# A change to a kernel

A Trainium2 kernel in raw Bass. Each change is traced through the code before it is run; then its result is given, and at the end why.

## The inputs

From the reference program:

~~~python
D_MODEL = 1024
BATCH = 1
SEQ = 256
DEPTH = 2
GRID_W = 64
CTX_LEN = 256
N_MIXERS = 2
N_HEADS = 16
N_KV_HEADS = 4
HEAD_DIM = D_MODEL // N_HEADS
GROUP = N_HEADS // N_KV_HEADS
Q_DIM = N_HEADS * HEAD_DIM
KV_DIM = N_KV_HEADS * HEAD_DIM
WINDOW = 128
BLOCK = 128
ROPE_THETA = 10000.0
ROPE_QUARTER = HEAD_DIM // 4
CONV_WIDTH = 3
D_FF = 2816
N_MOD = 9
RMS_EPS = 1e-6
NEG_INF = -1e30
HALF_STEP = 0.5
DEPTH_2 = 1
HEAD_DIM_2 = 64
ROPE_DIM = HEAD_DIM_2 // 4
ROPE_THETA_2 = 500000.0
NORM_EPS = 1e-6
ATTN_SCALE = HEAD_DIM_2 ** -0.5
NSA_HEADS = 8
NSA_GROUPS = 2
NSA_REP = NSA_HEADS // NSA_GROUPS
CMP_LEN = 32
CMP_STRIDE = 16
CMP_HIDDEN = 256
SEL_BLOCK = 64
SEL_TOPN = 8
WINDOW_2 = 512
WIN_QBLOCK = 128
NSA_QCHUNK = 64
MOBA_HEADS = 8
MOBA_BLOCK = 256
MOBA_TOPK = 3
MOBA_QCHUNK = 16
PAD_MULT = 256
D_FF_2 = ((-(-8 * D_MODEL // 3)) + 255) // 256 * 256
PLE_DIM = 256
IN_COLS = sum(IN_SPLITS)
IN_CUTS = tuple(int(c) for c in np.cumsum(IN_SPLITS)[:-1])
def setup_inputs(seed=0):
    out = dict(first_inputs(seed))
    for name, value in second_inputs(seed + 1).items():
        if name != "x":
            out[name + "_2"] = value
    return out
def setup_inputs(seed=0):
    import zlib
    import numpy as np
    out = dict(_drawn_inputs(seed))
    spreads = {}
    factors = {'attn_sink': 8.0,
     'nsa_q_gain_2': 7.18,
     'nsa_kc_gain_2': 8.0,
     'nsa_ks_gain_2': 8.0,
     'nsa_kw_gain_2': 8.0,
     'nsa_pe_k_2': 8.0,
     'nsa_pe_v_2': 3.951,
     'moba_q_gain_2': 7.178,
     'moba_k_gain_2': 8.0,
     'g_ple_2': 3.98}
    for name, (base, spread) in spreads.items():
        noise = np.random.default_rng([zlib.crc32(name.encode()), seed]).standard_normal(out[name].shape)
        drawn = base * np.exp(spread * noise) if base else spread * noise
        out[name] = __import__('jax').numpy.asarray(drawn.astype(out[name].dtype))
    for name, factor in factors.items():
        out[name] = (out[name] * factor).astype(out[name].dtype)
    return out
~~~

## The kernel

This version passes the check below. Parts that the changes do not touch are left out, as marked.

~~~python
from collections import namedtuple
from contextlib import ExitStack
import concourse.bass as bass
from concourse import mybir
F32 = mybir.dt.float32
F32R = mybir.dt.float32r
I32 = mybir.dt.int32
ALU = mybir.AluOpType
ACT = mybir.ActivationFunctionType
P = 128
D = 1024
NC = D // P
S = 256
T2 = 2 * S
D_FF = 2816
FFN_HALVES = (12, 10)
assert sum(FFN_HALVES) * P == D_FF
N_MOD = 9
HD = 64
EPS = 1e-6
UNIT = 2048
NEG = -1e30
TWO_PI_HI = 6.28125
TWO_PI_MID = 0.0019350051879882812
# ... lines 25 to 35 stand in the diff
    units, first = [], {}
    def phase(name, n, elems, src=None, at=0):
        first[name] = len(units)
        for ul in range(n):
            units.append(Unit(name, ul, src or name, at + ul, elems))
# ... lines 41 to 66 left out
UNITS, FIRST = weight_units()
COUNT = {name: sum(u.phase == name for u in UNITS) for name in FIRST}
def phase_units(*names):
    return [u for name in names for u in range(FIRST[name], FIRST[name] + COUNT[name])]
# ... lines 71 to 78 stand in the diff
def sum_out(o):
    return 2 * o + 1
def sum_in(i):
    return 2 * i if i < 7 else i + 6
def build(nc, t, out, vec_at):
    pe, dve, act, sp, pool = nc.tensor, nc.vector, nc.scalar, nc.sync, nc.gpsimd
    mem = ExitStack()
    def sb(name, shape, dt=F32, stack=None):
        return (stack or mem).enter_context(nc.sbuf_tensor(name, list(shape), dt))
    def sem(name):
        return nc.alloc_semaphore(name)
# ... lines 90 to 93 left out
    ident, ones, head_ones, swap1 = (mats[:, j, :] for j in range(4))
# ... lines 95 to 97 left out
    x = sb("x", [P, NC, T2])
    gate_tmp = sb("gate_tmp", [P, 2, T2])
    prod = sb("prod", [P, 2, T2])
# ... lines 101 to 110 stand in the diff
    ps_g = mem.enter_context(nc.psum_tensor("ps_g", [P, 4, 512], F32))
    ps_s = mem.enter_context(nc.psum_tensor("ps_s", [P, 4, 512], F32))
    ring = [gate_tmp[:, 0, :], gate_tmp[:, 1, :], prod[:, 0, :], prod[:, 1, :]]
# ... lines 114 to 124 stand in the diff
    h2 = [sb(f"b2_h{j}", [P, NC, S], F32R, b2) for j in range(2)]
    qk = sb("qk", [P, 18, S], F32, b2)
    gates = sb("gates", [P, 2 * NC, S], F32, b2)
# ... lines 128 to 137 left out
    early2 = ExitStack()
    to_row = sb("to_row", [P, NT, 2 * NT], F32, early2)
    from_row = sb("from_row", [2 * NT, NT, P], F32, early2)
    gate_t = sb("gate_t", [24, S], F32, early2)
    hid_t = sb("hid_t", [30, 2, S], F32, early2)
# ... lines 143 to 160 stand in the diff
    kc_tmp = small[:, 184:199]
    yt = yf.rearrange("p (a n) -> p a n", n=S)
    v_cmp = flat[0:15, 1, 0:5, :, :].rearrange("p a b c -> p (a b c)")[:, 0:2 * HD]
    KC = slice(128, 143)
    merged = gate_tmp[:, 0, :].rearrange("p (m n) -> p m n", m=2)
# ... lines 166 to 168 left out
    def mod_at(layer, k):
        a = (layer * N_MOD + k) * NC
        return mod_sb[:, a:a + NC, :]
# ... lines 172 to 174 left out
    def compress_w(kv, jp):
        if kv == 1:
# ... lines 177 to 183 stand in the diff
           (1, 8, 5, 0.5, 1)]
    def tokens_of(u):
        f = int(UNITS[u].phase[2]) if UNITS[u].phase[2:3].isdigit() else None
        return T2 if f in (0, 1, 2) or UNITS[u].phase in ("conv_cu", "conv_b", "conv_out") else S
    Item = namedtuple("Item", "q k n mask sink neg_sink weight v tile half qt first last open close")
# ... lines 189 to 225 left out
    def attention_plan(items, hid, b, kept):
        closed, n = [], 0
        for it in items:
            closed.append(n)
            n += it.close
# ... lines 231 to 233 left out
    turned = [ps_g[:, 3, :], ps_s[:, 2, :], ps_s[:, 3, :]]
    consts_in = sem("consts_in")
    x_in = sem("x_in")
# ... lines 237 to 250 stand in the diff
    sums_done, var_made, std_made, rstd_made, spread = (
        sem(n) for n in ("sums_done", "var_made", "std_made", "rstd_made", "spread"))
    ab_made = sem("ab_made")
    n_mult, n_shift, n_shift_z, n_high, n_low = (
        sem(n) for n in ("n_mult", "n_shift", "n_shift_z", "n_high", "n_low"))
    o_scaled, o_mult, o_added = (sem(n) for n in ("o_scaled", "o_mult", "o_added"))
    conv_step = sem("conv_step")
    pads_made = sem("pads_made")
    rot_turned, rot_made, rot_step = sem("rot_turned"), sem("rot_made"), sem("rot_step")
    neg_made = sem("neg_made")
    i_scores, i_top, i_max, i_exp, i_total, i_sum, i_normed, i_turned, i_copied, i_out, i_half, i_kept, i_sink = (
        sem(n) for n in ("i_scores", "i_top", "i_max", "i_exp", "i_total", "i_sum", "i_normed", "i_turned", "i_copied",
                         "i_out", "i_half", "i_kept", "i_sink"))
    gn_hi, gn_lo = sem("gn_hi"), sem("gn_lo")
    flat_made = sem("flat_made")
    angle_step, sines_made = sem("angle_step"), sem("sines_made")
    br_logits, br_sig, br_turned, br_copied, br_made = (
        sem(n) for n in ("br_logits", "br_sig", "br_turned", "br_copied", "br_made"))
    r_square, r_summed, r_var, r_std, r_rows, r_spread, r_normed = (
        sem(n) for n in ("r_square", "r_summed", "r_var", "r_std", "r_rows", "r_spread", "r_normed"))
    r_swapped, r_cos, r_sin, r_rotated = (sem(n) for n in ("r_swapped", "r_cos", "r_sin", "r_rotated"))
    c_first, c_hidden, c_turned, c_hid_c, c_second = (
        sem(n) for n in ("c_first", "c_hidden", "c_turned", "c_hid_c", "c_second"))
    kc_copied, vc_copied, kc_squared, kc_summed, kc_var, kc_std, kc_step, kc_swapped, kc_made = (
        sem(n) for n in ("kc_copied", "vc_copied", "kc_squared", "kc_summed", "kc_var", "kc_std", "kc_step",
                         "kc_swapped", "kc_made"))
    merge_a, merge_sum, merge_hi, merge_lo = (sem(n) for n in ("merge_a", "merge_sum", "merge_hi", "merge_lo"))
    p_hi, p_lo = sem("p_hi"), sem("p_lo")
    pair_done, pair_mult, pair_added = sem("pair_done"), sem("pair_mult"), sem("pair_added")
# ... lines 280 to 312 stand in the diff
            sp.wait_ge(pair_added, pair + 1)
# ... lines 314 to 344 stand in the diff
            for j in range(nt):
                mm = pe.matmul(ps_s[:, 0, j:j + 1], ssum[:, j * P:(j + 1) * P], ones[:, 0:1], start=True, stop=True)
            mm.then_inc(sums_done, 1)
            pe.wait_ge(rstd_made, r + 1)
            for j in range(nt):
                mm = pe.matmul(ps_s[:, 1, j * P:(j + 1) * P], tok[:, 4 + j:5 + j].to_broadcast([P, P]), ident,
                               start=True, stop=True)
            mm.then_inc(spread, 1)
        def normed(i):
            return lambda k: pe.wait_ge(n_low, 8 * i + k + 1)
        def feature_unit(u, acts, kc, mt, T, ready=None):
# ... lines 356 to 359 left out
            for m in range(mt):
                for k in range(kc):
                    if ready is not None and m == 0:
                        ready(k)
                    for n, (wp, ap) in enumerate(PARTS):
                        mm = pe.matmul(ps_g[:, 2 * (u % 2) + m, 0:T], w[wp][:, k, m * P:(m + 1) * P],
                                       acts[ap][:, k, 0:T], start=(k == 0 and n == 0),
                                       stop=(k == kc - 1 and n == 2))
            mm.then_inc(unit_done, 1)
        def token_unit(u, acts, n_tiles):
# ... lines 370 to 372 left out
            for i in range(n_tiles):
                for k in range(NC):
                    for n, (wp, ap) in enumerate(PARTS):
                        mm = pe.matmul(ps_g[:, 2 * (u % 2) + i // 2, S * (i % 2):S * (i % 2) + S],
# ... lines 377 to 392 stand in the diff
            a = HALVED[FIRST[f"gu{f}a"]]
            feature_phase(f"dn{f}a", hid, n0, 1, T, lambda k: pe.wait_ge(half_lo, a + k + 1))
            feature_phase(f"gu{f}b", h, NC, 2, T)
            b = HALVED[FIRST[f"gu{f}b"]]
            feature_phase(f"dn{f}b", hid, n1, 1, T, lambda k: pe.wait_ge(half_lo, b + k + 1))
        def conv():
            feature_phase("conv_cu", h1, NC, 2, T2, normed(1))
            feature_phase("conv_b", h1, NC, 2, T2)
            b = HALVED[FIRST["conv_b"]]
            feature_phase("conv_out", hid1, NC, 2, T2, lambda k: pe.wait_ge(half_lo, b + k // 2 + 1))
# ... lines 403 to 408 left out
        def attention(a):
# ... lines 410 to 415 left out
            def turn_probs(i):
# ... lines 417 to 420 left out
                for k in range(-(-it.n // P)):
                    w = min(P, it.n - k * P)
                    mm = pe.transpose(turned[i % 3][0:w, k * P:(k + 1) * P],
                                      score_slots[i % 4][:, k * P:k * P + w], ident)
                mm.then_inc(i_turned, 1)
            def outputs(i):
# ... lines 427 to 432 left out
                for k in range(last):
                    mm = pe.matmul(ps_s[it.half * HD:(it.half + 1) * HD, a.closed[i] % 2, it.qt * P:(it.qt + 1) * P],
                                   it.v[k], prod[0:w, i % 2, k * P:(k + 1) * P],
                                   start=(it.first and k == 0), stop=(it.last and k == last - 1))
                mm.then_inc(i_out, 1)
# ... lines 438 to 444 left out
            pe.wait_ge(i_kept, a.kept + a.items[-1].tile + 1)
        def attn_layer():
# ... lines 447 to 453 stand in the diff
                if n == 0:
                    rotate1(0, q0, k_raw[:, :, 0:S])
                else:
# ... lines 457 to 463 stand in the diff
            pe.wait_ge(gn_lo, 1)
            for k in range(NC):
                for n, (wp, ap) in enumerate(PARTS):
                    mm = pe.matmul(ps_s[0:24, 2, 0:S], gn[wp][:, k * 24:(k + 1) * 24], h2[ap][:, k, :],
                                   start=(k == 0 and n == 0), stop=(k == NC - 1 and n == 2))
            mm.then_inc(br_logits, 1)
        def branch_turn():
            pe.wait_ge(br_sig, 1)
            for qt in range(2):
                mm = pe.transpose(ps_s[:, 3, qt * 24:(qt + 1) * 24], gate_t[:, qt * P:(qt + 1) * P], ident[0:24, 0:24])
            mm.then_inc(br_turned, 1)
        def sum_rows(pairs):
            for pair in pairs:
                pe.wait_ge(r_square, pair + 1)
                for j in (2 * pair, 2 * pair + 1):
                    mm = pe.matmul(ps_s[0:2 * NT, 0, 0:S], to_row[:, j, :],
# ... lines 480 to 482 left out
        def compress(kv):
# ... lines 484 to 486 left out
            for jp in range(16):
                mm = pe.matmul(ps_s[0:30, 1, 0:S], flat[:, kv, jp, :, :].rearrange("p g c -> p (g c)"),
                               compress_w(kv, jp), start=(jp == 0), stop=(jp == 15))
            mm.then_inc(c_first, 1)
        BANKS = (2, 3, 0)
        def spread_rows(pairs, normed_before):
# ... lines 493 to 495 left out
            for n, pair in enumerate(pairs):
                for j in (2 * pair, 2 * pair + 1):
                    mm = pe.matmul(ps_s[:, BANKS[n], S * (j % 2):S * (j % 2) + S], from_row[:, j, :], rows[:],
# ... lines 499 to 565 left out
        def up_phase():
            for u in phase_units("w_up"):
# ... lines 568 to 570 left out
                for m in range(2):
                    for src in range(2):
                        for k in range(4):
                            for n, (wp, ap) in enumerate(PARTS):
                                mm = pe.matmul(ps_g[:, 2 * (u % 2) + m, src * S:(src + 1) * S],
# ... lines 576 to 578 left out
        def ple():
# ... lines 580 to 585 left out
            for pair in range(NC // 2):
                for m in (2 * pair, 2 * pair + 1):
                    for k in range(2):
                        for n, (wp, ap) in enumerate(PARTS):
                            mm = pe.matmul(ps_g[:, pair, S * (m % 2):S * (m % 2) + S], w[wp][:, k, m * P:(m + 1) * P],
# ... lines 591 to 619 left out
        rstd(sum_in(7), S)
        ffn(4, 7, h2, hid2, S)
# ... lines 622 to 659 stand in the diff
                cols = slice(n * half, (n + 1) * half)
# ... lines 661 to 674 stand in the diff
            dve.tensor_scalar(tok[:, 0:nt], ps_s[:, 0, 0:nt], 1.0 / D, EPS, ALU.mult, ALU.add).then_inc(var_made, 1)
            dve.wait_ge(std_made, r + 1)
            dve.reciprocal(tok[:, 4:4 + nt], tok[:, 0:nt]).then_inc(rstd_made, 1)
            dve.wait_ge(spread, r + 1)
            return ps_s[:, 1, 0:T]
        def norm_in(i, h):
            if i < 6:
                layer, k, n, streams = IN[i]
                dve.scalar_tensor_tensor(ab[:, 0], mod_at(layer, k + 1), 1.0, g_at(layer, n),
                                         ALU.add, ALU.mult).then_inc(ab_made, 1)
            T = S * (IN[i][3] if i < 6 else 1)
            r = rstd(sum_in(i), T)
            def multiply(c):
                if c >= 4:
                    dve.wait_ge(n_low, 8 * i + c - 3)
                if i < 6:
                    ins = dve.tensor_tensor(ring[c % 4][:, 0:T], x[:, c, 0:T], r, ALU.mult)
                else:
                    ins = dve.scalar_tensor_tensor(ring[c % 4][:, 0:T], x[:, c, 0:T], vec(IN2[i], c), r,
# ... lines 694 to 704 left out
        def norm_out(o):
            layer, k, n, weight, streams = OUT[o]
            T = S * streams
# ... lines 708 to 710 left out
            def multiply(c):
                buf = ring[c % 4][:, 0:T]
                dve.wait_ge(o_scaled, 8 * sum(OUT[a][4] for a in range(o)) + streams * (c + 1))
                dve.tensor_tensor(buf, buf, r, ALU.mult).then_inc(o_mult, 1)
            multiply(0)
            for c in range(NC):
# ... lines 717 to 719 left out
                dve.tensor_tensor(x[:, c, 0:T], x[:, c, 0:T], ring[c % 4][:, 0:T], ALU.add).then_inc(o_added, 1)
            dve.wait_ge(o_added, 8 * o + 8)
        def turn_of(u, hid=None, keep_off=False):
            ph, ul = UNITS[u].phase, UNITS[u].ul
            T = tokens_of(u)
            j = u % 2
            if ph[:2] == "gu":
                dve.wait_ge(gate_made, GATED[u] + 1)
                if HALVED[u] >= 2:
                    dve.wait_ge(half_lo, HALVED[u] - 1)
                dve.tensor_tensor(prod[:, j, 0:T], gate_tmp[:, j, 0:T], ps_g[:, 2 * j + 1, 0:T],
# ... lines 731 to 737 stand in the diff
                dve.wait_ge(unit_done, u + 1)
                dve.wait_ge(half_lo, HALVED[u])
                dve.tensor_tensor(prod[:], y[:, 2 * ul:2 * ul + 2, :], ps_g[:, 2 * j:2 * j + 2, :],
                                  ALU.mult).then_inc(evac, 1)
            elif ph == "dn4a" or ph[:2] == "dn" and ph[3] == "b":
# ... lines 743 to 746 left out
                dve.tensor_tensor(d, d, ps_g[:, 2 * j, 0:T], ALU.add).then_inc(evac, 1)
            elif ph == "w_out":
                d = x[:, 2 * ul:2 * ul + 2, 0:S]
                dve.wait_ge(unit_done, u + 1)
                dve.tensor_tensor(d, d, ps_g[:, 2 * j:2 * j + 2, 0:S], ALU.add).then_inc(evac, 1)
            if not keep_off and u + 2 < len(UNITS):
# ... lines 753 to 756 left out
                                  ALU.subtract).then_inc(half_lo, 1)
            elif ph == "conv_cu":
# ... lines 759 to 765 stand in the diff
                    else:
                        dve.wait_ge(conv_step, 3 * ul + n)
                        ins = dve.scalar_tensor_tensor(yc, src, w_tap, yc, ALU.mult, ALU.add)
                    ins.then_inc(conv_step, 1)
            elif ph == "conv_b":
# ... lines 771 to 789 stand in the diff
            dve.wait_ge(rot_turned, rr + 1)
            if rr:
                dve.wait_ge(rot_made, rr + 1)
            dve.tensor_tensor(dst, src, cos, ALU.mult).then_inc(rot_step, 1)
            dve.tensor_tensor(m1, ps_s[:, 0, :].rearrange("p (a n) -> p a n", a=2), sin,
                              ALU.mult).then_inc(rot_step, 1)
            dve.wait_ge(rot_step, 2 * rr + 2)
            dve.tensor_tensor(dst, dst, m1, ALU.add).then_inc(rot_made, 1)
        def attention(a):
            N = len(a.items)
            def top(i):
# ... lines 801 to 804 left out
                dve.tensor_tensor_reduce(score_slots[i % 4][:, 0:it.n], ps_g[:, i % 3, 0:it.n], it.mask, 1.0,
                                         -3.0e38, ALU.add, ALU.max, stats[:, 0, i:i + 1]).then_inc(i_top, 1)
            def bias(i):
                it = a.items[i]
                dve.wait_ge(i_top, a.b + i + 1)
                if it.sink is None:
                    ins = dve.tensor_scalar(stats[:, 1, i:i + 1], stats[:, 0, i:i + 1], -0.125, None, ALU.mult)
                else:
                    ins = dve.tensor_scalar(stats[:, 1, i:i + 1], stats[:, 0, i:i + 1], -0.125, it.neg_sink,
# ... lines 814 to 822 left out
            def normalise(i):
# ... lines 824 to 829 left out
                if it.weight is None:
                    ins = dve.tensor_scalar(p, p, stats[:, 4, i:i + 1], None, ALU.mult)
                else:
                    ins = dve.tensor_scalar(p, p, stats[:, 4, i:i + 1], it.weight, ALU.mult, ALU.mult)
# ... lines 834 to 850 left out
                if 0 <= s - 6 < N:
                    keep_low(s - 6)
# ... lines 853 to 859 stand in the diff
                if n == 0:
                    dve.wait_ge(evac, q0)
                    rotate1(0, k_raw[:, :, 0:S], k1[:, :, 0:S])
                    dve.tensor_copy(k1[:, :, S:T2], k_raw[:, :, S:T2]).then_inc(rot_made, 1)
                else:
                    rotate1(n, q_raw[:, 2 * n - 2:2 * n, :], q1[:, 2 * n - 2:2 * n, :])
            rotate1(4, q_raw[:, 6:8, :], q1[:, 6:8, :])
# ... lines 867 to 873 stand in the diff
        def step(ins):
            steps[0] += 1
            ins.then_inc(angle_step, 1)
            dve.wait_ge(angle_step, steps[0])
        pos_f, turns_f, kf, ang = (sq[:, 0, 0:S], sq[:, 0, S:T2], sq[:, 1, 0:S], sq[:, 1, S:T2])
# ... lines 879 to 900 left out
        BANKS = (2, 3, 0)
# ... lines 902 to 1006 left out
        def last_of(name):
            return phase_units(name)[-1]
# ... lines 1009 to 1013 left out
        turns(FFN_UNITS[0], hid1, last_off=True)
# ... lines 1015 to 1018 left out
        dve.memset(wide[:, :, :, 0:1], 0.0).then_inc(pads_made, 1)
        dve.memset(wide[:, :, :, S + 1:S + 2], 0.0).then_inc(pads_made, 1)
        dve.wait_ge(pads_made, 2)
        turns(phase_units("conv_cu"))
        dve.wait_ge(conv_step, 3 * NC)
        turns(phase_units("conv_b"), hid1)
        turns(phase_units("conv_out"), last_off=True)
        mods_there(last_of("conv_out"))
        norm_out(1)
        norm_in(2, h1)
        put_off(last_of("conv_out"))
        turns(FFN_UNITS[1], hid1, last_off=True)
        mods_there(last_of("dn1b"))
        norm_out(2)
# ... lines 1033 to 1044 stand in the diff
        turns(FFN_UNITS[3], hid1, last_off=True)
        norm_out(5)
        norm_in(6, h2)
        put_off(last_of("dn3b"))
# ... lines 1049 to 1052 left out
        dve.wait_ge(evac, FIRST["gu4a"])
        norm_in(7, h2)
        put_off(last_of("w_out"))
        turns(FFN_UNITS[4], hid2, last_off=True)
        dve.wait_ge(evac, FIRST["ple_gate"])
# ... lines 1058 to 1060 left out
    def scalar_program():
        def high_split(u):
            half = UNITS[u].elems // 2
            act.wait_ge(raw_in[u % 2], 16 * (u // 2 + 1))
            if u >= 2:
                act.wait_ge(unit_done, u - 1)
            for n in range(2):
                cols = slice(n * half, (n + 1) * half)
                act.activation(w_hi[u % 2][:, cols], w_raw[u % 2][:, cols], ACT.Copy).then_inc(hi_made, 1)
        def square(r, c, src, T):
            if c == 0:
                if r:
                    act.wait_ge(sums_done, r)
                dst = ssum[:, 0:T]
            else:
                if c > 2:
                    act.wait_ge(sq_added, 7 * r + c - 2)
                dst = sq[:, c % 2, 0:T]
            act.activation(dst, src, ACT.Square).then_inc(sq_made, 1)
        def first_mods():
# ... lines 1081 to 1096 stand in the diff
            act.activation(tok[:, 8:9], tok[:, 8:9], ACT.Sqrt)
            return lambda: (act.wait_ge(var_made, r + 1),
                            act.activation(tok[:, 0:nt], tok[:, 0:nt], ACT.Sqrt).then_inc(std_made, 1))
        def norm_in(i, h):
            streams = IN[i][3] if i < 6 else 1
            T = S * streams
# ... lines 1103 to 1116 left out
        def norm_out(o):
            layer, k, n, weight, streams = OUT[o]
            T = S * streams
# ... lines 1120 to 1137 left out
        def turn_of(u, hid=None, keep_off=False):
            ph, ul = UNITS[u].phase, UNITS[u].ul
            T = tokens_of(u)
# ... lines 1141 to 1183 left out
            elif ph in ("conv_out", "attn_o", "w_out"):
                act.wait_ge(evac, u + 1)
                r = {"conv_out": sum_out(1), "attn_o": sum_out(4), "w_out": sum_in(7)}[ph]
                src = x if ph == "w_out" else y
# ... lines 1188 to 1192 left out
        def attention(a):
            N = len(a.items)
            def exponent(i):
# ... lines 1196 to 1198 left out
                ins = act.activation(p, p, ACT.Exp, bias=stats[:, 1, i:i + 1], scale=0.125,
                                     accum_out=stats[:, 2, i:i + 1])
                if it.sink is not None:
                    ins.then_inc(i_sink, 1)
                    ins = act.activation(stats[:, 3, i:i + 1], it.sink, ACT.Exp, bias=stats[:, 1, i:i + 1])
                ins.then_inc(i_exp, 1)
            def copy_turned(i):
# ... lines 1206 to 1210 left out
                act.activation(prod[0:w, i % 2, 0:m], turned[i % 3][0:w, 0:m], ACT.Copy).then_inc(i_copied, 1)
            def keep_high(i):
                it = a.items[i]
                if it.close:
                    act.wait_ge(i_out, a.b + i + 1)
                    act.activation(a.hid[0][:, it.tile, 0:S], ps_s[:, a.closed[i] % 2, 0:S],
                                   ACT.Copy).then_inc(i_half, 1)
            for s in range(N + 6):
# ... lines 1219 to 1221 left out
                    copy_turned(s - 3)
                if 0 <= s - 6 < N:
# ... lines 1224 to 1230 stand in the diff
            attention(att1)
            act.wait_ge(i_kept, NC)
            turns(phase_units("attn_o"), last_off=True)
# ... lines 1234 to 1241 stand in the diff
                (to_row[:], t["to_row"]),
                (from_row[:], t["from_row"]),
                (gate_n[:], t["gate_n"]),
                (p_in[:], t["p"]),
                (pos_i[:], t["positions"].partition_broadcast(P)),
            ]
            for dst, src in loads:
                act.dma_start(dst, src).then_inc(loads2_in, 16)
# ... lines 1250 to 1302 left out
        def last_of(name):
            return phase_units(name)[-1]
        first_mods()
        norm_in(0, h1)
        turns(FFN_UNITS[0], hid1, last_off=True)
# ... lines 1308 to 1316 left out
        turns(FFN_UNITS[1], hid1, last_off=True)
# ... lines 1318 to 1320 left out
        turns(FFN_UNITS[2], hid1, last_off=True)
# ... lines 1322 to 1328 left out
        turns(FFN_UNITS[3], hid1, last_off=True)
# ... lines 1330 to 1339 left out
        turns(FFN_UNITS[4], hid2, last_off=True)
# ... lines 1341 to 1344 left out
    def pool_program():
# ... lines 1346 to 1366 left out
        for i in range(1, 7):
            T = T2 if i < 5 else S
# ... lines 1369 to 1384 left out
def _units(w, kc, cols):
    import numpy as np
    K, N = w.shape
    assert K == kc * P and N % cols == 0
    return np.ascontiguousarray(w.reshape(kc, P, N // cols, cols).transpose(2, 1, 0, 3)
                                .reshape(N // cols, P, kc * cols))
# ... lines 1391 to 1398 left out
def layout(i):
# ... lines 1400 to 1424 left out
    add("inv_freq", np.tile(np.concatenate([f2, f2, np.zeros(HD - 16, f32)]), 2))
# ... lines 1426 to 1445 left out
    ang = np.stack([(tok // 64).astype(f32)[:, None] * inv, (tok % 64).astype(f32)[:, None] * inv], axis=1)
    ang = np.repeat(ang[:, :, None, :], 2, axis=2).reshape(S, HD)
    t["rope1"] = np.ascontiguousarray(np.stack([np.tile(np.cos(ang).T, (2, 1)), np.tile(np.sin(ang).T, (2, 1))], axis=1)).astype(f32)
    band = np.zeros((P, 2, T2), f32)
    for qt in range(2):
        off = np.abs(np.arange(S)[None, :] - (qt * P + np.arange(P))[:, None])
        band[:, qt, 0:S] = np.where(off <= 128, 0.0, NEG)
# ... lines 1453 to 1459 stand in the diff
            gu, dn = i["ffn_w_gu"][l, j], i["ffn_w_down"][l, j]
            t[f"gu{l}{j}"] = _units(_paired(gu[:, :D_FF], gu[:, D_FF:]), NC, 2 * P)
            t[f"dn{l}{j}a"] = _units(dn[:n0 * P], n0, P)
            t[f"dn{l}{j}b"] = _units(dn[n0 * P:], n1, P)
    cw = i["conv_w_in"][0]
    t["conv_cu"] = _units(_paired(cw[:, D:2 * D], cw[:, 2 * D:]), NC, 2 * P)
    t["conv_b"] = _units(cw[:, :D], NC, 2 * P)
# ... lines 1467 to 1510 left out
~~~

## The check

Each version is built for the chip and then run in the instruction-level simulator with its race detector on. The run must end, and the outputs must be finite and agree with the reference within bounds. A version can fail by a data race, a semaphore race, a deadlock, NaN or inf, wrong values, a read of memory that it has not written, or a refusal by the build. The simulator fills memory that was never written with NaN and refuses most reads of bytes that still belong to an earlier tile. The race detector takes semaphore waits and drains, with what follows from them, as order. Queue order serves between TensorE's matmuls and transposes, except in the row-tile case below; on another engine it does not order a compute instruction's write after an earlier compute instruction's read, whatever the distance. It also counts as data races, when nothing orders them, two engines on one PSUM bank and 32-partition quadrant, reads included; two matmuls from different row tiles of one tiling mode into one bank and quadrant; and two Pool instructions in which different Q7 cores both read or both write the same 16 partitions, the cores being counted from each operand's start partition. A wait on an engine's compute instruction covers its earlier compute instructions. Most reads of SBUF or PSUM bytes last written under another tensor's name are refused, padding included.

## Change 1, to the kernel above

~~~diff
--- before.py
+++ after.py
@@ -25,11 +25,8 @@
 TWO_PI_LO = 3.019916050561733e-07
 PI_SAFE = 3.1415925
 PARTS = ((0, 0), (0, 1), (1, 0))
-N_FIRST = 2 * NC + 1
+N_FIRST = 2 * NC
 N_MODS = 2 * N_MOD * NC
-STEPS = 2 * NC
-BY_PE = 12
-SUMMED = N_FIRST - BY_PE
 NT = 14
 Unit = namedtuple("Unit", "phase ul src at elems")
 def weight_units():
@@ -71,8 +68,9 @@
 def numbered(units, start=0):
     return {u: start + n for n, u in enumerate(units)}
 FFN_UNITS = [phase_units(f"gu{f}a", f"dn{f}a", f"gu{f}b", f"dn{f}b") for f in range(5)]
-MOD_OF = numbered(FFN_UNITS[0] + phase_units("conv_cu", "conv_out") + FFN_UNITS[1] + FFN_UNITS[2], N_FIRST)
-assert len(MOD_OF) + N_FIRST == N_MODS - 1
+MOD_OF = numbered((FFN_UNITS[0] + phase_units("conv_cu", "conv_b", "conv_out") + FFN_UNITS[1]
+                   + FFN_UNITS[2])[:N_MODS - N_FIRST], N_FIRST)
+assert len(MOD_OF) + N_FIRST == N_MODS
 GU = [f"gu{f}{h}" for f in range(5) for h in "ab"]
 GATED = numbered(sorted(phase_units("conv_cu", *GU)))
 HALVED = numbered(sorted(phase_units("conv_b", *GU)))
@@ -101,10 +99,9 @@
     sq = sb("sq", [P, 2, T2])
     ssum = sb("ssum", [P, T2])
     tok = sb("tok", [P, 9])
-    mod_acc = sb("mod_acc", [P, 2, 2, P])
-    stats = mod_acc[:].rearrange("p a b n -> p (a b n)")[:, 0:5 * 64].rearrange("p (a n) -> p a n", n=64)
+    stats = sb("stats", [P, 5, 64])
     y = sb("y", [P, NC, T2])
-    mod_raw = [sb(f"mod_raw{j}", [P, NC, P]) for j in range(2)]
+    mod_raw = [sb(f"mod_raw{j}", [P, D]) for j in range(2)]
     mod_sb = sb("mod_sb", [P, N_MODS, 2])
     cond = sb("cond", [P, NC, 2])
     ab = sb("ab", [P, 2, NC, 2])
@@ -114,11 +111,19 @@
     score_slots = [gate_tmp[:, 0, :], gate_tmp[:, 1, :], sq[:, 0, :], sq[:, 1, :]]
     b1 = ExitStack()
     h1 = [sb(f"h{j}", [P, NC, T2], F32R, b1) for j in range(2)]
-    wide = sb("wide", [P, NC, 2, S + 2], F32, b1)
+    wide = sb("wide", [P, 2, 2, S + 2], F32, b1)
+    cond_b = sb("cond_b", [P, 2, D], F32, b1)
     early1 = ExitStack()
-    w_mod = [y[:].rearrange("p a (b n) -> p (a b) n", n=P).rearrange("p (m k) n -> p m k n", m=4)]
-    w_mod += [sb(f"w_mod{j}", [P, 4, NC, P], F32, early1)[:] for j in range(3)]
+    w_scale = [y[:].rearrange("p a (b n) -> p (a b) n", n=P).rearrange("p (m k) n -> p m k n", m=4),
+               sb("w_scale", [P, 4, NC, P], F32, early1)[:]]
+    w_shift = sb("w_shift", [P, NC, D], F32, early1)
     early1.close()
+    apart = ExitStack()
+    sb("skip0", [P, NC, T2], F32, apart)
+    kv_raw = sb("kv_raw", [P, 8 * S], F32, apart)
+    sb("skip1", [P, NC, T2], F32, apart)
+    q_raw = sb("q_raw", [P, NC, S], F32, apart)
+    apart.close()
     hid1 = [sb(f"hid{j}", [P, FFN_HALVES[0], T2], F32R, b1) for j in range(2)]
     b1.close()
     b2 = ExitStack()
@@ -143,18 +148,16 @@
     rows = sb("rows", [2 * NT, S], F32, early2)
     early2.close()
     hid2 = [sb(f"b2_hid{j}", [P, FFN_HALVES[0], S], F32R, b2) for j in range(2)]
-    turn = wide[:].rearrange("p a b c -> p (a b c)")[:, 0:3 * 4 * P].rearrange("p (n m) -> p n m", n=3)
     b_mod = vecs[:, vec_at["b_mod"]:vec_at["b_mod"] + 2 * N_MODS].rearrange("p (m s) -> p m s", s=2)
-    wf = wide[:].rearrange("p a b c -> p (a b c)")
-    k_raw = wf[:, 0:4 * S].rearrange("p (a n) -> p a n", a=2)
-    v_tok1 = wf[:, 4 * S:8 * S].rearrange("p (a n) -> p a n", a=4)
-    q_raw = wf[:, 8 * S:16 * S].rearrange("p (a n) -> p a n", a=8)
+    dump = ps_s[:, 2:4, :].rearrange("p a n -> p (a n)")
+    k_raw = kv_raw[:, 0:4 * S].rearrange("p (a n) -> p a n", a=2)
+    v_tok1 = kv_raw[:, 4 * S:8 * S].rearrange("p (a n) -> p a n", a=4)
     yf = y[:].rearrange("p a b -> p (a b)")
     q1 = yf[:, 0:8 * S].rearrange("p (a n) -> p a n", a=8)
     k1 = yf[:, 8 * S:12 * S].rearrange("p (a n) -> p a n", a=2)
     m1 = yf[:, 12 * S:14 * S].rearrange("p (a n) -> p a n", a=2)
-    band = mod_raw[0][:].rearrange("p a b -> p (a b)").rearrange("p (q n) -> p q n", q=2)
-    rope1 = mod_raw[1][:, 0:4, :].rearrange("p a b -> p (a b)").rearrange("p (q n) -> p q n", q=2)
+    band = mod_raw[0][:].rearrange("p (q n) -> p q n", q=2)
+    rope1 = mod_raw[1][:, 0:2 * S].rearrange("p (q n) -> p q n", q=2)
     branch = small[:, 0:48].rearrange("p (q n) -> p q n", q=2)
     hid_c = small[:, 48:168].rearrange("p (k m n) -> p k m n", k=2, m=2)
     kc = small[:, 168:183]
@@ -177,7 +180,7 @@
             return yt[:, jp, :]
         if jp < 8:
             return x[:, jp, S:T2]
-        return mod_raw[(jp - 8) // 4][:, 2 * (jp % 4):2 * (jp % 4) + 2, :].rearrange("p a b -> p (a b)")
+        return mod_raw[(jp - 8) // 4][:, S * (jp % 4):S * (jp % 4) + S]
     IN = [(0, 0, 0, 2), (0, 3, 2, 2), (0, 6, 4, 2), (1, 0, 0, 2), (1, 3, 2, 2), (1, 6, 4, 1)]
     IN2 = {6: "g_mix", 7: "g_ffn", 8: "g_ple"}
     OUT = [(0, 2, 1, 0.5, 2), (0, 5, 3, 1.0, 2), (0, 8, 5, 0.5, 2), (1, 2, 1, 0.5, 2), (1, 5, 3, 1.0, 1),
@@ -237,14 +240,16 @@
     band_in, rope1_in = sem("band_in"), sem("rope1_in")
     loads2_in = sem("loads2_in")
     stored = sem("stored")
-    w_mod_in = [sem(f"w_mod_in{j}") for j in range(6)]
+    cond_in = sem("cond_in")
+    scale_in = [sem(f"scale_in{j}") for j in range(2)]
+    shift_in = [sem(f"shift_in{j}") for j in range(2)]
     raw_in = [sem(f"raw_in{j}") for j in range(2)]
     mod_in = [sem(f"mod_in{j}") for j in range(2)]
     hi_made, lo_made = sem("hi_made"), sem("lo_made")
     unit_done, evac = sem("unit_done"), sem("evac")
     gate_made, half_hi, half_lo = sem("gate_made"), sem("half_hi"), sem("half_lo")
     cond_made = sem("cond_made")
-    first_acc, mod_step, mod_done, mod_kept = sem("first_acc"), sem("mod_step"), sem("mod_done"), sem("mod_kept")
+    mod_step, first_mod = sem("mod_step"), sem("first_mod")
     by_pe, copied_by_pe, first_turned = sem("by_pe"), sem("copied_by_pe"), sem("first_turned")
     first_kept = sem("first_kept")
     sq_made, sq_added = sem("sq_made"), sem("sq_added")
@@ -280,33 +285,24 @@
     def sync_program():
         for dst, src in ((vecs[:], t["vecs"]), (mats[:], t["mats"]), (swap2[:], t["swap2"])):
             sp.dma_start(dst, src).then_inc(consts_in, 16)
-        def mods(dst, g, n, arrived):
-            sp.dma_start(dst, t["w_mod"][g:g + n].rearrange("m p k n -> p m k n")).then_inc(arrived, 16)
-        mods(w_mod[3], BY_PE, 4, w_mod_in[0])
-        mods(mod_raw[0][:].unsqueeze(1), BY_PE + 4, 1, w_mod_in[1])
-        mods(mod_raw[1][:].unsqueeze(1), BY_PE + 5, 1, w_mod_in[2])
-        mods(w_mod[0], 0, 4, w_mod_in[3])
-        mods(w_mod[1], 4, 4, w_mod_in[4])
+        sp.dma_start(cond_b[:], t["cond"].partition_broadcast(P)).then_inc(cond_in, 16)
+        def shifts(a, b):
+            for g in range(a, b):
+                sp.dma_start(w_shift[:, g, :], t["w_mod"][g]).then_inc(shift_in[g % 2], 16)
+        sp.dma_start(w_scale[0], t["w_scale"][0]).then_inc(scale_in[0], 16)
         sp.dma_start(x[:, :, 0:S], t["x"]).then_inc(x_in, 16)
+        shifts(0, 4)
         sp.dma_start(x[:, :, S:T2], t["ctx"]).then_inc(x_in, 16)
-        mods(w_mod[2], 8, 4, w_mod_in[5])
-        after_gap = MOD_OF[FIRST["conv_out"]]
+        sp.dma_start(w_scale[1], t["w_scale"][1]).then_inc(scale_in[1], 16)
+        shifts(4, NC)
         for u, unit in enumerate(UNITS):
             if u >= 2:
                 sp.wait_ge(lo_made, 2 * (u - 2) + 2)
             sp.dma_start(w_raw[u % 2][:, 0:unit.elems], t[unit.src][unit.at]).then_inc(raw_in[u % 2], 16)
-            g = MOD_OF.get(u, 0)
-            if g == after_gap:
-                g = 0
-            if u == FIRST["conv_b"]:
-                g = after_gap
-            if u == FIRST["attn_kv"]:
-                g = N_MODS - 1
-            if g > N_FIRST:
-                if g == N_FIRST + 1:
-                    sp.wait_ge(first_acc, STEPS * SUMMED)
-                else:
-                    sp.wait_ge(mod_step, STEPS * (g - N_FIRST - 1))
+            if u in MOD_OF:
+                g = MOD_OF[u]
+                if g >= N_FIRST + 2:
+                    sp.wait_ge(mod_step, 2 * (g - N_FIRST - 1))
                 sp.dma_start(mod_raw[g % 2][:], t["w_mod"][g]).then_inc(mod_in[g % 2], 16)
         for pair in range(NC // 2):
             two = slice(2 * pair, 2 * pair + 2)
@@ -314,31 +310,20 @@
             sp.dma_start(out[:, two, :], x[:, two, 0:S]).then_inc(stored, 16)
         sp.wait_ge(stored, 16 * (NC // 2))
     def tensor_program():
-        def partition_sum(bank, col, slot):
-            for s in range(2):
-                mm = pe.matmul(ps_s[:, bank, col + s:col + s + 1], mod_acc[:, slot, s, :], ones[:, 0:1],
-                               start=True, stop=True)
-            return mm
-        def first_sum(n):
-            pe.wait_ge(first_acc, STEPS * (n + 1))
-            partition_sum(2, 2 * (BY_PE + n), n % 2).then_inc(mod_done, 1)
         def first_mods():
             pe.wait_ge(consts_in, 48)
             pe.wait_ge(cond_made, 1)
-            first_sum(0)
-            for n, due in enumerate(((1, 2), (3,), (4,))):
-                pe.wait_ge(w_mod_in[3 + n], 16)
+            for n in range(2):
+                pe.wait_ge(scale_in[n], 16)
                 for k in range(NC):
-                    mm = pe.matmul(ps_s[0:2, n % 2, :], cond[:, k, :], w_mod[n][:, :, k, :],
+                    mm = pe.matmul(ps_g[0:2, n, :], cond[:, k, :], w_scale[n][:, :, k, :],
                                    start=(k == 0), stop=(k == NC - 1))
                 mm.then_inc(by_pe, 1)
-                for m in due:
-                    first_sum(m)
                 pe.wait_ge(copied_by_pe, n + 1)
                 for m in range(4):
-                    mm = pe.transpose(ps_s[:, 2, 2 * (4 * n + m):2 * (4 * n + m) + 2],
-                                      turn[0:2, n, m * P:(m + 1) * P], ident[0:2, 0:2])
-            mm.then_inc(first_turned, 1)
+                    mm = pe.transpose(ps_g[:, 2 + n, 2 * m:2 * m + 2], ring[n][0:2, m * P:(m + 1) * P],
+                                      ident[0:2, 0:2])
+                mm.then_inc(first_turned, 1)
         def rstd(r, T):
             nt = T // P
             pe.wait_ge(sq_added, 7 * (r + 1))
@@ -377,16 +362,9 @@
                                        acts[ap][:, k, i * P:(i + 1) * P], w[wp][:, k, :],
                                        start=(k == 0 and n == 0), stop=(k == NC - 1 and n == 2))
             mm.then_inc(unit_done, 1)
-        def mod_sum(g):
-            pe.wait_ge(mod_step, STEPS * (g - N_FIRST + 1))
-            if g > N_FIRST + 1:
-                pe.wait_ge(mod_kept, g - N_FIRST - 1)
-            partition_sum(2 + g % 2, 0, g % 2).then_inc(mod_done, 1)
         def feature_phase(name, acts, kc, mt, T, ready=None):
             for u in phase_units(name):
                 feature_unit(u, acts, kc, mt, T, ready if u == FIRST[name] else None)
-                if u in MOD_OF:
-                    mod_sum(MOD_OF[u])
         def ffn(f, i, h, hid, T):
             n0, n1 = FFN_HALVES
             feature_phase(f"gu{f}a", h, NC, 2, T, normed(i))
@@ -447,7 +425,6 @@
             kv = FIRST["attn_kv"]
             feature_unit(kv, h1, NC, 2, T2, normed(4))
             token_unit(kv + 1, h1, 4)
-            mod_sum(N_MODS - 1)
             q0 = FIRST["attn_q"]
             for n, u in enumerate(phase_units("attn_q")):
                 feature_unit(u, h1, NC, 2, S)
@@ -457,7 +434,6 @@
                     rotate1(n, q0 + n, q_raw[:, 2 * n - 2:2 * n, :])
             rotate1(4, q0 + 4, q_raw[:, 6:8, :])
             pe.wait_ge(rot_made, 6)
-            pe.wait_ge(mod_kept, N_MODS - N_FIRST)
             attention(att1)
             feature_phase("attn_o", hid1, NC, 2, S)
         def branch_matmuls():
@@ -622,38 +598,26 @@
         rstd(sum_in(8), S)
         ple()
     def vector_program():
-        def accumulate(slot, w, signal, signalled):
-            for k in range(NC):
-                for s in range(2):
-                    acc = mod_acc[:, slot, s, :]
-                    if k == 0:
-                        ins = dve.tensor_scalar(acc, w[:, 0, :], cond[:, 0, s:s + 1], None, ALU.mult)
-                    else:
-                        dve.wait_ge(signal, signalled + 2 * (k - 1) + s + 1)
-                        ins = dve.scalar_tensor_tensor(acc, w[:, k, :], cond[:, k, s:s + 1], acc, ALU.mult, ALU.add)
-                    ins.then_inc(signal, 1)
+        def products(w, g, done, before):
+            for s in range(2):
+                if s == 0 and before:
+                    dve.wait_ge(done, before - 1)
+                dve.tensor_tensor_reduce(dump if s == 0 else w, w, cond_b[:, s, :], 1.0, b_mod[:, g, s:s + 1],
+                                         ALU.mult, ALU.add, mod_sb[:, g, s:s + 1]).then_inc(done, 1)
         def first_mods():
             dve.memset(tok[:], 1.0).then_inc(first_kept, 1)
             dve.wait_ge(consts_in, 48)
-            dve.wait_ge(cond_made, 1)
-            dve.wait_ge(w_mod_in[0], 16)
-            for n in range(SUMMED + 1):
-                if n == 4:
-                    dve.wait_ge(w_mod_in[1], 16)
-                if n == 5:
-                    dve.wait_ge(w_mod_in[2], 16)
-                if n >= 2:
-                    dve.wait_ge(mod_done, n - 1)
-                if n < SUMMED:
-                    w = w_mod[3][:, n] if n < 4 else mod_raw[0][:]
-                    accumulate(n % 2, w, first_acc, STEPS * n)
-                else:
-                    accumulate(n % 2, mod_raw[1][:], mod_step, 0)
-            dve.wait_ge(first_turned, 1)
-            dve.wait_ge(mod_done, SUMMED)
-            dve.tensor_tensor(mod_sb[:, 0:N_FIRST, :], ps_s[:, 2, 0:2 * N_FIRST].rearrange("p (m s) -> p m s", s=2),
-                              b_mod[:, 0:N_FIRST, :], ALU.add).then_inc(first_kept, 1)
-            dve.wait_ge(first_kept, 2)
+            dve.wait_ge(cond_made, 2)
+            for n in range(2):
+                for g in range(4 * n, 4 * n + 4):
+                    dve.wait_ge(shift_in[g % 2], 16 * (g // 2 + 1))
+                    products(w_shift[:, g, :], g, first_mod, 2 * g)
+                tiles = slice(NC + 4 * n, NC + 4 * n + 4)
+                dve.wait_ge(first_turned, n + 1)
+                dve.tensor_tensor(mod_sb[:, tiles, :], ps_g[:, 2 + n, 0:8].rearrange("p (m s) -> p m s", s=2),
+                                  b_mod[:, tiles, :], ALU.add).then_inc(first_kept, 1)
+            dve.wait_ge(first_kept, 3)
+            dve.wait_ge(first_mod, 2 * NC)
         def low_split(u):
             half = UNITS[u].elems // 2
             for n in range(2):
@@ -661,14 +625,10 @@
                 dve.wait_ge(hi_made, 2 * u + n + 1)
                 dve.tensor_tensor(w_lo[u % 2][:, cols], w_raw[u % 2][:, cols], w_hi[u % 2][:, cols].bitcast(F32),
                                   ALU.subtract).then_inc(lo_made, 1)
-        def mod_keep(g):
-            dve.wait_ge(mod_done, SUMMED + g - N_FIRST + 1)
-            dve.tensor_tensor(mod_sb[:, g, :], ps_s[:, 2 + g % 2, 0:2], b_mod[:, g, :],
-                              ALU.add).then_inc(mod_kept, 1)
         def mod_products(g):
-            dve.wait_ge(mod_in[g % 2], ((g - N_FIRST - 1) // 2 + 1) * 16)
-            dve.wait_ge(mod_done, SUMMED + g - N_FIRST - 1)
-            accumulate(g % 2, mod_raw[g % 2][:], mod_step, STEPS * (g - N_FIRST))
+            n = g - N_FIRST
+            dve.wait_ge(mod_in[g % 2], 16 * (n // 2 + 1))
+            products(mod_raw[g % 2][:], g, mod_step, 2 * n)
         def rstd(r, T):
             nt = T // P
             dve.wait_ge(sums_done, r + 1)
@@ -731,7 +691,9 @@
                                   ALU.mult).then_inc(evac, 1)
             elif ph == "conv_cu":
                 dve.wait_ge(gate_made, GATED[u] + 1)
-                dve.tensor_tensor(wide[:, ul, :, 1:S + 1], gate_tmp[:, j, :].rearrange("p (s n) -> p s n", s=2),
+                if ul >= 2:
+                    dve.wait_ge(conv_step, 3 * (ul - 1))
+                dve.tensor_tensor(wide[:, j, :, 1:S + 1], gate_tmp[:, j, :].rearrange("p (s n) -> p s n", s=2),
                                   ps_g[:, 2 * j + 1, :].rearrange("p (s n) -> p s n", s=2),
                                   ALU.mult).then_inc(evac, 1)
             elif ph == "conv_b":
@@ -759,7 +721,7 @@
                 dve.wait_ge(evac, u + 1)
                 yc = y[:, ul, :].rearrange("p (s n) -> p s n", s=2)
                 for n, tap in enumerate((1, 0, 2)):
-                    src = wide[:, ul, :, tap:tap + S]
+                    src = wide[:, j, :, tap:tap + S]
                     w_tap = vec("conv_w", tap * NC + ul)
                     if n == 0:
                         ins = dve.tensor_scalar(yc, src, w_tap, None, ALU.mult)
@@ -771,19 +733,17 @@
                 dve.wait_ge(half_hi, HALVED[u] + 1)
                 dve.tensor_tensor(hid[1][:, 2 * ul:2 * ul + 2, :], prod[:],
                                   hid[0][:, 2 * ul:2 * ul + 2, :].bitcast(F32), ALU.subtract).then_inc(half_lo, 1)
-            if u in MOD_OF:
-                mod_keep(MOD_OF[u])
-                if not keep_off:
-                    mod_products(MOD_OF[u] + 1)
+            if u in MOD_OF and not keep_off:
+                mod_products(MOD_OF[u])
         def turns(us, hid=None, last_off=False):
             for u in us:
                 turn_of(u, hid, last_off and u == us[-1])
         def put_off(u):
             low_split(u + 2)
             if u in MOD_OF:
-                mod_products(MOD_OF[u] + 1)
+                mod_products(MOD_OF[u])
         def mods_there(u):
-            dve.wait_ge(mod_kept, MOD_OF[u] - N_FIRST + 1)
+            dve.wait_ge(mod_step, 2 * (MOD_OF[u] - N_FIRST))
         def rotate1(rr, src, dst):
             cos = rope1[:, 0:1, :].to_broadcast([P, 2, S])
             sin = rope1[:, 1:2, :].to_broadcast([P, 2, S])
@@ -853,7 +813,6 @@
         def attn_layer():
             q0 = FIRST["attn_q"]
             turns(phase_units("attn_kv"))
-            mod_keep(N_MODS - 1)
             dve.wait_ge(rope1_in, 16)
             for n, u in enumerate(phase_units("attn_q")):
                 turn_of(u)
@@ -867,7 +826,6 @@
             dve.tensor_scalar(vec("neg_sink", 0, 16), vec("sink", 0, 16), -1.0, None, ALU.mult).then_inc(neg_made, 1)
             dve.wait_ge(neg_made, 1)
             dve.wait_ge(band_in, 16)
-            dve.wait_ge(mod_done, SUMMED + N_MODS - N_FIRST)
             attention(att1)
             turns(phase_units("attn_o"), last_off=True)
         steps = [0]
@@ -1033,12 +991,12 @@
         norm_in(3, h1)
         put_off(last_of("dn1b"))
         turns(FFN_UNITS[2], hid1, last_off=True)
-        mods_there(last_of("dn2b"))
+        mods_there(max(MOD_OF))
         norm_out(3)
         norm_in(4, h1)
         put_off(last_of("dn2b"))
         attn_layer()
-        dve.wait_ge(mod_kept, N_MODS - N_FIRST)
+        dve.wait_ge(mod_step, 2 * (N_MODS - N_FIRST))
         norm_out(4)
         norm_in(5, h1)
         put_off(last_of("attn_o"))
@@ -1081,16 +1039,17 @@
             act.wait_ge(consts_in, 48)
             act.activation(cond[:], vec("cond", 0, 2 * NC).rearrange("p (k s) -> p k s", s=2),
                            ACT.Silu).then_inc(cond_made, 1)
-            for n in range(3):
+            act.wait_ge(cond_in, 16)
+            act.activation(cond_b[:], cond_b[:], ACT.Silu).then_inc(cond_made, 1)
+            for n in range(2):
                 act.wait_ge(by_pe, n + 1)
-                act.activation(turn[0:2, n, :], ps_s[0:2, n % 2, :], ACT.Copy).then_inc(copied_by_pe, 1)
-                if n < 2:
+                act.activation(ring[n][0:2, :], ps_g[0:2, n, :], ACT.Copy).then_inc(copied_by_pe, 1)
+                if n == 0:
                     act.wait_ge(x_in, 32)
-                    for c in range(4 * n, 4 * n + 4):
+                    for c in range(NC):
                         square(sum_in(0), c, x[:, c, :], T2)
-                else:
-                    high_split(0)
-                    high_split(1)
+            high_split(0)
+            high_split(1)
             act.wait_ge(first_kept, 1)
         def rstd(r, T):
             nt = T // P
@@ -1224,7 +1183,7 @@
                     keep_high(s - 6)
         def attn_layer():
             turns(phase_units("attn_kv"))
-            act.wait_ge(mod_done, SUMMED + N_MODS - N_FIRST)
+            act.wait_ge(mod_step, 2 * (N_MODS - N_FIRST))
             act.dma_start(band, t["band"]).then_inc(band_in, 16)
             act.dma_start(rope1, t["rope1"]).then_inc(rope1_in, 16)
             turns(phase_units("attn_q"))
@@ -1234,8 +1193,8 @@
         def second_loads():
             loads = [
                 (x[:, :, S:T2], t["cw1"][0].rearrange("p (k n) -> p k n", k=8)),
-                (mod_raw[0][:].rearrange("p a b -> p (a b)"), t["cw1"][1][:, 0:1024]),
-                (mod_raw[1][:].rearrange("p a b -> p (a b)"), t["cw1"][1][:, 1024:2048]),
+                (mod_raw[0][:], t["cw1"][1][:, 0:1024]),
+                (mod_raw[1][:], t["cw1"][1][:, 1024:2048]),
                 (y[:, 0:4, :].rearrange("p a b -> p (a b)"), t["cw1"][2]),
                 (y[:, 4:8, :].rearrange("p a b -> p (a b)"), t["cw1"][3]),
                 (causal[:], t["causal"]),
@@ -1453,7 +1412,10 @@
     t["band"] = band
     t["x"] = np.ascontiguousarray(_fmajor(i["x"][0]))
     t["ctx"] = np.ascontiguousarray(_fmajor(i["ctx"][0]))
-    t["w_mod"] = np.concatenate([_units(i["w_mod"][l], NC, P) for l in range(2)]).reshape(-1, P, NC, P)
+    t["cond"] = np.ascontiguousarray(np.stack([i["c"][0], i["c_ctx"]]))
+    t["w_scale"] = np.ascontiguousarray(
+        _units(i["w_mod"][0][:, D:2 * D], NC, P).reshape(2, 4, P, NC, P).transpose(0, 2, 1, 3, 4))
+    t["w_mod"] = np.ascontiguousarray(np.concatenate([i["w_mod"][n].T for n in range(2)]).reshape(-1, P, D))
     n0, n1 = FFN_HALVES
     for l in range(2):
         for j in range(2):
~~~

### Trace

1. Hunks in order.
- N_FIRST becomes 16; STEPS, BY_PE and SUMMED go; MOD_OF now covers conv_b and is cut to 128 units.
- `stats` gets its own tensor; `mod_raw` is [P, D]; `wide` shrinks to two slots.
- `cond_b`, `w_scale`, `w_shift`, `kv_raw` and `q_raw` are new; `dump` is ps_s banks 2 and 3.
- Semaphores: cond_in, scale_in[2], shift_in[2], first_mod are new; w_mod_in, first_acc, mod_done, mod_kept go.
- Sync: new first loads, and mod loads paced by mod_step.
- Tensor: first_mods moves to ps_g; partition_sum and mod_sum go.
- Vector: `products` replaces accumulate and mod_keep; conv uses slot j; the mod waits change.
- Scalar: Silu of cond_b, copies to ring[n]; the band load waits on mod_step.
- Host: cond, w_scale and a transposed w_mod.

2. MOD_OF count. An FFN has 12+8+10+8 = 38 units, so three have 114; conv adds 8+4+4 = 16, giving 130. The slice keeps 144-16 = 128, and the assertion holds. After FFN 0, g reaches 53, and norm_out(0) needs 16..23. After conv g reaches 69, and norm_out(1) needs 40..47. After FFN 1 g reaches 107, above the 72..87 of norm_in(3). The tiles arrive in time.

3. Space. `wide` falls from 16,512 to 4,128 bytes and `cond_b` adds 8,192. early1 stays at 16+32 = 48 KiB, the span of the two 24 KiB hid tensors. `apart` is 16+8+16+8 = 48 KiB at the same start. kv_raw therefore lies on the last 8 KiB of hid1[0] and q_raw on the last 8 KiB of hid1[1]. Attention output needs only tiles 0..7 of each, which are the skipped 16 KiB. No overlap is live.

4. mod_raw reload. For g = 18 the queue waits `mod_step` ≥ 2*(18-17) = 2, which is both products of g = 16, the last user of slot 0. For g = 143 it waits 252, which is through g = 141. At most one load per parity is outstanding, so `mod_in[g % 2]` is unambiguous.

5. The first loads use a different scheme: `sp.dma_start(w_shift[:, g, :], t["w_mod"][g]).then_inc(shift_in[g % 2], 16)`. `shifts(0, 4)` issues g = 0, 1, 2, 3 and `shifts(4, NC)` issues 4..7, with no wait in the sync program among them. So shift_in[0] collects 16 each from g = 0, 2, 4, 6, and shift_in[1] from 1, 3, 5, 7.

6. The reader is `dve.wait_ge(shift_in[g % 2], 16 * (g // 2 + 1))`. For g = 0 it asks shift_in[0] ≥ 16 while g = 2 may be in flight on the same semaphore. Does anything order load 2's increments after this wait? The sync queue waits on nothing before issuing it. Does queue order make load 0 finish first? The Trainium skill's DMA page says completion is not FIFO per issuing engine. It also says two in-flight DMAs sharing a semaphore can satisfy a wait meant for the first before that one has landed, and asks for one semaphore per in-flight slot.

7. Concretely, each load is split over engines whose +1 writes land independently. Some of load 0's 16 increments can be missing while early ones of load 2 fill the count to 16. The same holds at g = 2 (32, with 4 outstanding) and at g = 4 (48, with 6). Only g = 6 and 7 wait for the full total of 64. Thus the wait at g = 0 can be met by different increments, a semaphore race. Compare the totals: `x_in` is waited at 32 and `consts_in` at 48, each the whole of its loads, and scale_in has one load per semaphore.

8. `products`. For s = 0, `dve.wait_ge(done, before - 1)` orders the rewrite of dump after the previous dump write: before = 2g, so 2g-1 counts the previous s = 0. For s = 1 the output is `w`, which s = 0 has just read as input. No wait stands between the two, since the wait is under `if s == 0 and before`. Queue order on VectorE does not order a write after an earlier read under the check. This is a data race on w_shift[:, 0, :], if the detector reports such a pair, at the first pair, and again on mod_raw later. It comes after the wait of step 6.

9. Bank use of dump. Banks 2 and 3 of ps_s were used by the removed mod sums; rstd uses 0 and 1. In attention, PE transposes into banks 2 and 3 only after normalised probabilities, which VectorE produces after all products. A wait on a VectorE instruction covers its earlier ones, which keeps the dropped `pe.wait_ge(mod_kept, ...)` from being missed there.

10. First ps_g use. PE fills ps_g bank n, signals by_pe, and ScalarE copies to ring[n]; PE waits copied_by_pe, then transposes into bank 2+n. VectorE reads bank 2+n after `first_turned` ≥ n+1. ring[0] is later rewritten by norm_in, whose program has already waited for both turns. The transposes are finished by then.

11. conv slots. For ul = 2 the write to wide[:, 0] waits conv_step ≥ 3, the three taps of ul = 0; for ul = 7 it waits 18, the taps through ul = 5. Both slots' pads are set by the memsets and waited through pads_made ≥ 2. Ordered.

12. Band and rope. ScalarE waits mod_step ≥ 256 = 2*128 before reloading mod_raw, covering the last in-place write. `cond_b` is read after cond_made ≥ 2, which follows cond_in ≥ 16.

13. Weighing. Two candidates remain; the first is certain from the code rather than from data, the second only likely. The shared shift_in waits come first in program order: VectorE meets `shift_in[0] >= 16` before it issues any product. The unordered in-place write of `w` follows one instruction later. The forecast is a semaphore race on shift_in, with the data race on `w` as the next candidate.

Verdict before the run: it fails with a semaphore race (chance of passing: 5 in 100).

### Result

The version failed with a semaphore race.

~~~text
SemaphoreRace: DVE (I-13545) waits for semaphore $109 shift_in0 >= 16, which can be met by SP (I-55) (incremented it to 16) and also by SP (I-63) (incremented it to 64): on hardware the wait may pass after either.
~~~

## Trying a fix

Steps 6 and 7 found the named fault. DVE's `shift_in0 >= 16` is meant for g = 0, yet SP's I-63, which brings the count to 64, can also meet it: loads 0, 2, 4 and 6 share it unpaced. Grouping loads by half gives each semaphore one total, 64. Step 8's unordered write of `w` is mended too.

~~~diff
--- before.py
+++ after.py
@@ -289,5 +289,5 @@
         def shifts(a, b):
             for g in range(a, b):
-                sp.dma_start(w_shift[:, g, :], t["w_mod"][g]).then_inc(shift_in[g % 2], 16)
+                sp.dma_start(w_shift[:, g, :], t["w_mod"][g]).then_inc(shift_in[g // 4], 16)
         sp.dma_start(w_scale[0], t["w_scale"][0]).then_inc(scale_in[0], 16)
         sp.dma_start(x[:, :, 0:S], t["x"]).then_inc(x_in, 16)
@@ -601,6 +601,6 @@
         def products(w, g, done, before):
             for s in range(2):
-                if s == 0 and before:
-                    dve.wait_ge(done, before - 1)
+                if s:
+                    dve.wait_ge(done, before + 1)
                 dve.tensor_tensor_reduce(dump if s == 0 else w, w, cond_b[:, s, :], 1.0, b_mod[:, g, s:s + 1],
                                          ALU.mult, ALU.add, mod_sb[:, g, s:s + 1]).then_inc(done, 1)
@@ -611,5 +611,5 @@
             for n in range(2):
                 for g in range(4 * n, 4 * n + 4):
-                    dve.wait_ge(shift_in[g % 2], 16 * (g // 2 + 1))
+                    dve.wait_ge(shift_in[n], 64)
                     products(w_shift[:, g, :], g, first_mod, 2 * g)
                 tiles = slice(NC + 4 * n, NC + 4 * n + 4)
~~~

Each `shift_in` now receives four increments of 16 and is waited only at 64, so no other load can meet the wait. Before the second product overwrites `w`, `before + 1` counts the first product. That wait also orders the next write of `dump`, since its value equals the next call's old `before - 1`. No space or semaphore is added. The remaining risk is a hidden fault in the overlays, the `dump` banks or left-out lines. Chance of passing: 72 in 100.

The patched version passed the check.

The pass confirms that the shared `shift_in` waits were the named fault (the patched version was not run on a chip). The patch cures it with more order than needed: the products of g = 0 now wait for g = 1 to 3 too, so that overlap is given up. The added wait in `products` was not tested alone, so no run shows that "unordered write" to be a fault. No other printed place needs mending: `mod_in` is paced by `mod_step`.

## Why change 1 failed

The deciding rule is on the Trainium skill's DMA page: a DMA's increments come from engines that finish independently, so with two loads in flight on one semaphore a wait can pass before the first has landed. The page reports stale data from this on trn2, so a chip could take products from bytes not yet loaded. Before the change each early load had its own `w_mod_in` semaphore, waited at its full 16.

The trace in hindsight. The forecast was right, by the right cause: steps 5 to 7 decided it, and their counts of 16, 32, 48 and 64 hold.

Step 8's data race, "This is a data race on w_shift[:, 0, :]", was at most likely: it was drawn from the check's rule that queue order on VectorE does not order a write after an earlier read. No run reported it: the first message names a wait that comes ahead of every product, and the patched version ran with a wait added there. It rests on that rule and the printed code, not on a run.

The other numbers recount correctly: 128 units, 252 for g = 143, 256 for the band load, 18 for ul = 7. The pass closes, for the checker, the doubts on overlays, `dump` and conv slots.

To carry over. When a change puts several DMA loads on one semaphore, check whether a later load's increments are ordered after the wait for an earlier one, or after the increments which that wait counts. If they are ordered after neither, wait only for the total of all loads that can be in flight, or give each load its own semaphore.
